# A change to a kernel

A Trainium2 kernel in raw Bass. Each change is traced through the code before it is run; then its result is given, and at the end why.

## The inputs

From the reference program:

~~~python
D_MODEL = 1024
BATCH = 1
SEQ = 256
DEPTH = 2
DEC_BATCH = 8
DEC_SEQ = 1
PAST_LEN = 1024
PAGE_SIZE = 128
N_EVEN = (DEPTH + 1) // 2
N_ODD = DEPTH // 2
MIX_WIDTH = D_MODEL
CONV_CH = MIX_WIDTH // 2
CONV_GROUPS = 8
CONV_W = 3
SGU_CH = MIX_WIDTH // 2
SGU_GROUPS = 4
SGU_GROUP_CH = SGU_CH // SGU_GROUPS
CHUNK = 128
N_HEADS = 16
HEAD_DIM = MIX_WIDTH // N_HEADS
N_KV_HEADS = 4
GROUP = N_HEADS // N_KV_HEADS
ROPE_DIM = HEAD_DIM // 4
ROPE_THETA = 500000.0
IDX_HEADS = 8
IDX_DIM = 64
IDX_ROPE_DIM = IDX_DIM // 4
TOPK_MAX = 256
Q_BLOCK = 64
D_FF = 256 * ((8 * D_MODEL // 3 + 255) // 256)
N_EXPERTS = 8
TOP_K = 2
D_EXPERT = D_MODEL
ALPHA = (2 * DEPTH) ** 0.25
BETA = (8 * DEPTH) ** -0.25
LN_EPS = 1e-5
EVEN_IN = 3 * CONV_CH + 2 * SGU_CH
EVEN_SPLITS = [CONV_CH, 2 * CONV_CH, 3 * CONV_CH, 3 * CONV_CH + SGU_CH]
Q_END = N_HEADS * HEAD_DIM
K_END = Q_END + N_KV_HEADS * HEAD_DIM
V_END = K_END + N_KV_HEADS * HEAD_DIM
QI_END = V_END + IDX_HEADS * IDX_DIM
~~~

The reference program's inputs, by name, type and shape:

~~~text
x_prompt: float32 [1, 256, 1024]
x_sample: float32 [8, 1, 1024]
cache_k: float32 [1, 80, 128, 4, 64]
cache_v: float32 [1, 80, 128, 4, 64]
cache_kidx: float32 [1, 80, 128, 64]
state_conv: float32 [1, 8, 2, 512]
page_table: int32 [8, 8]
ln1_g: float32 [2, 1024]
ln1_b: float32 [2, 1024]
ln2_g: float32 [2, 1024]
ln2_b: float32 [2, 1024]
w_in_even: float32 [1, 1024, 2560]
conv_w: float32 [1, 3, 512]
sgu_ln_g: float32 [1, 512]
sgu_ln_b: float32 [1, 512]
sgu_w: float32 [1, 4, 128, 128]
sgu_b: float32 [1, 4, 128]
w_out_even: float32 [1, 1024, 1024]
ffn_w1: float32 [1, 1024, 2816]
ffn_w3: float32 [1, 1024, 2816]
ffn_w2: float32 [1, 2816, 1024]
w_in_odd: float32 [1, 1024, 2120]
w_out_odd: float32 [1, 1024, 1024]
router_w: float32 [1, 1024, 8]
router_b: float32 [1, 8]
moe_w1: float32 [1, 8, 1024, 1024]
moe_w3: float32 [1, 8, 1024, 1024]
moe_w2: float32 [1, 8, 1024, 1024]
~~~

## The kernel

This version passes the check below. Parts that the changes do not touch are left out, as marked.

~~~python
from contextlib import ExitStack
import numpy as np
import concourse.bass as bass
from concourse import mybir
F32 = mybir.dt.float32
I32 = mybir.dt.int32
U32 = mybir.dt.uint32
ALU = mybir.AluOpType
ACT = mybir.ActivationFunctionType
AX = mybir.AxisListType.X
P = 128
D = 1024
KD = D // P
TP, TS = 256, 8
T = TP + TS
CH = 512
# ... lines 17 to 19 left out
CAP = 96
WIDE = 128
ROUNDS = -(-(TP + TS) // CAP)
MAXP = NE + 6
# ... lines 24 to 32 left out
NSLOT = 6
# ... lines 34 to 37 left out
class Count:
    def __init__(self, sem):
        self.sem, self.base, self.k, self.phase = sem, 0, 0, 0
    def inc(self, ins, by=1):
        ins.then_inc(self.sem, by)
        self.k += by
        return self.base + self.k
    def enter(self, i, per):
        self.start, self.per = self.base + self.k, per
        self.base, self.k, self.phase = self.start + i * per, 0, self.start
    def leave(self, n):
        assert self.k == self.per, (self.k, self.per)
        self.base, self.k = 0, self.start + n * self.per
        self.phase = 0
def build(nc, x_cols, cache_k, cache_v, cache_kidx, state_conv, state_cols, vec_cols, page_table,
# ... lines 53 to 57 left out
    with ctx:
# ... lines 59 to 61 left out
        def sem(name):
            return ctx.enter_context(nc.semaphore(name))
# ... lines 64 to 71 left out
        cache = sb("cache", [P, 2048])
        square = sb("square", [P, 5, P])
# ... lines 74 to 121 left out
        fin = sb("fin", [P, 3, 16])
# ... lines 123 to 127 left out
        before = square[:, 3, :]
        all1 = square[:, 4, :]
        ps = [ctx.enter_context(nc.psum_tensor(f"ps{i}", [P, 512], F32)) for i in range(8)]
# ... lines 131 to 160 left out
        tail = hT[:, 17:22, :].rearrange("p c t -> p (c t)")
# ... lines 162 to 171 left out
        xrow = flat(hT)[:, 0:3072].rearrange("p (t d) -> p t d", t=3)
# ... lines 173 to 182 left out
        lfin = spare[:, 500:516]
        sgate = spare[0:8, 520:584].rearrange("p (k s) -> p k s", k=2)
# ... lines 185 to 188 left out
        olast = flat(yT)[:, 0:CH]
# ... lines 190 to 208 left out
        res = scr[:, :].rearrange("p (t k d) -> p t k d", t=3, k=2)
# ... lines 210 to 216 left out
        slab_in = [sem(f"slab_in{s}") for s in range(NSLOT + 1)]
# ... lines 218 to 242 left out
        ge_done, tally_done, key_read = sem("ge_done"), sem("tally_done"), sem("key_read")
        qw_done = sem("qw_done")
        k_in = [sem(f"k_in{i}") for i in range(2)]
        v_in = [sem(f"v_in{i}") for i in range(2)]
        k_mm = sem("k_mm")
        smax_done, sexp_done = sem("smax_done"), sem("sexp_done")
        spt_done, spt_copied, sv_done, om_done = sem("spt_done"), sem("spt_copied"), sem("sv_done"), sem("om_done")
# ... lines 250 to 256 stand in the diff
        chosen, counted, passes_ready = sem("chosen"), sem("counted"), sem("passes_ready")
        sel_ready, sel_done, sel_copied = sem("sel_ready"), sem("sel_done"), sem("sel_copied")
        xg_in, rowk_ready, gb_in = sem("xg_in"), sem("rowk_ready"), sem("gb_in")
        list_ready, xq_t, xq_copied = sem("list_ready"), sem("xq_t"), sem("xq_copied")
        k_used, m_used, w13_done, w2_done = sem("k_used"), sem("m_used"), sem("w13_done"), sem("w2_done")
        gated, h_done, h_t, h_copied, o_free = sem("gated"), sem("h_done"), sem("h_t"), sem("h_copied"), sem("o_free")
        res_in = [sem(f"res_in{t}") for t in range(3)]
        zeros_ready, rows_cleared = sem("zeros_ready"), sem("rows_cleared")
        own_ready, sum_done, lpart, lfold = sem("own_ready"), sem("sum_done"), sem("lpart"), sem("lfold")
        fvar, fstd, final_ready = sem("fvar"), sem("fstd"), sem("final_ready")
# ... lines 267 to 278 left out
        G_UP = G_EOUT + KD
# ... lines 280 to 284 left out
        def tiles_at(i):
            return (0, 3, 6, 8, 12, 14, 16)[i] if isinstance(i, int) else 3 * i - 2
        def rows_at(i):
            return CAP * i if isinstance(i, int) and i < 4 else CAP * i + WIDE - CAP
        def home(s, i):
            return (s - (min(i, 3) if isinstance(i, int) else 3)) % (NSLOT + 1)
        def moe_slab(s, i):
            where = slot[home(s, i)][:, :] if home(s, i) < NSLOT else seventh
            if s < 4:
                return where.rearrange("p (k w n) -> p k w n", k=2, w=2)
            return where.rearrange("p (k n) -> p k n", k=4)
# ... lines 296 to 299 left out
        def _(sp):
            last = [None] * NSLOT
            def slot_free(s, value):
                if last[s] is not None:
                    sp.wait_ge(group_done, last[s])
                last[s] = value
            def load(s, dst, src):
                sp.dma_start(dst, src).then_inc(slab_in[s], 16)
            w = w_in_even[0].rearrange(kdim, p=P)
            for n, (s, c) in enumerate(zip(S_EIN, EIN_ORDER)):
# ... lines 310 to 318 left out
                else:
                    if n == 1:
                        sp.wait_ge(first_in, 16)
                    else:
                        sp.wait_ge(slab_in[S_EIN[n - 2]], 16)
# ... lines 324 to 361 left out
            load(S_OIN[2], slab(S_OIN[2], KD, 512), w[:, :, 1024:1536])
            for c in range(2):
                slot_free(S_OIN[3 + c], G_OIN + 14 + 4 * c)
                v = slab(S_OIN[3 + c], KD, 512)
                for i in range(4):
                    for a in range(2):
                        src = 512 * c + 256 * a + 64 * i
                        load(S_OIN[3 + c], v[:, :, P * i + 64 * a:P * i + 64 * a + 64], w[:, :, src:src + 64])
# ... lines 370 to 372 left out
            sp.dma_start(tail[:, 0:682], c_tail[:, :]).then_inc(mask_in, 16)
# ... lines 374 to 376 left out
            load_keys(0)
            load_keys(2)
            for c, s in enumerate(S_OOUT):
                slot_free(s, G_OOUT + 4 * (c + 1))
                for half in range(2):
                    v = slab(s, KD, 512)[64 * half:64 * half + 64]
                    for j in range(2):
                        src = w_out_odd[0, 512 * j + 256 * half:512 * j + 256 * half + 256, 512 * c:512 * c + 512]
                        load(s, v[:, 4 * j:4 * j + 4, :], src.rearrange("(i d) n -> d i n", d=64))
            def load_expert(s, e, i):
                if s < 4:
                    for w, src in enumerate((moe_w1[0], moe_w3[0])):
# ... lines 389 to 396 stand in the diff
                elif s == 4:
                    sp.wait_ge(m_used, i + 1)
                else:
                    sp.wait_ge(w13_done if s == 3 else w2_done, tiles_at(i + 1))
            sp.wait_ge(z_copied, 2)
            sp.dma_start(conv_p[0, 0], zrow[0:2, :]).then_inc(even_stored, 16)
# ... lines 403 to 421 left out
            sp.wait_ge(so_done, 1)
            for s in range(4):
                load_expert(s, 0, 0)
            for s in (4, 5):
                slot_free(s, None)
                load_expert(s, 0, 0)
            sp.wait_ge(passes_ready, 1)
            many = sp.value_load(npass[0:1, 0:1], min_val=1, max_val=MAXP - 7)
            sp.wait_ge(list_ready, 1)
            def next_expert(i):
                e = sp.value_load(qlist[0:1, i:i + 1] if isinstance(i, int) else qlist[0:1, bass.ds(i, 1)],
                                  min_val=0, max_val=2 * NE - 1) % NE
                for s in range(NSLOT):
                    if not isinstance(i, int) or i > 3:
                        used(s, i - 1)
                    elif s:
                        used(s - 1, i - 1)
                    elif i > 1:
                        used(5, i - 2)
                    load_expert(s, e, i)
            next_expert(1)
            for i in range(2, 6):
                next_expert(i)
            with sp.Fori(6, many + 7) as i:
# ... lines 446 to 451 stand in the diff
                sp.dma_start(y_s[:, 0, 256 * j:256 * j + 256], ys[32 * j:32 * j + 8, :]).then_inc(y_stored, 16)
            for stored, n in ((even_stored, 3), (state_stored, 1), (kv_stored, 6), (y_stored, 6)):
                sp.wait_ge(stored, 16 * n)
        @block.gpsimd
        def _(pool):
            pool.memset(ones[:], 1.0 / D).then_inc(pool_consts, 1)
            pool.memset(one8[:], 1.0).then_inc(pool_consts, 1)
            pool.iota(iota24[:], pattern=[[0, 3], [1, 8]], base=0, channel_multiplier=0,
                      allow_small_or_imprecise_dtypes=True).then_inc(pool_consts, 1)
            pool.iota(iotac[:], pattern=[[1, CAP]], base=1, channel_multiplier=0,
# ... lines 462 to 473 left out
            pool.affine_select(out=wsT, in_=wsT, pattern=[[0, 4], [1, P]], compare_op=ALU.is_ge, fill=0.0,
                               base=0, channel_multiplier=-1).then_inc(causal_w, 1)
            pool.dma_start(conv_s[0, :, 0, :], str_[1:16:2, :]).then_inc(state_stored, 16)
            pool.wait_ge(slab_in[S_EIN[1]], 16)
# ... lines 478 to 542 left out
            for a, v in enumerate((ln2_g, ln2_b)):
                pool.dma_start(cache[:, D * a:D * a + D], v[1:2, :].to_broadcast([P, D])).then_inc(gb_in, 16)
            for a, v in enumerate((ln1_g, ln1_b)):
                pool.dma_start(gbc[a], v[1:2, :].to_broadcast([P, D])).then_inc(gb_in, 16)
            pool.wait_ge(rows_cleared, 16)
            pool.wait_ge(rowk_ready, 1)
            for t in range(3):
                m = P if t < 2 else 8
                pool.wait_ge(xhat_done, t + 1)
                for k in range(2):
                    pool.indirect_dma_start(out=r_rows, out_offset=bass.IndirectOffsetOnAxis(
                                                ap=rowk[0:m, t, k:k + 1].bitcast(U32), axis=0),
                                            in_=xrow[0:m, t, :], in_offset=None).then_inc(rows_stored, 16)
            pool.wait_ge(rows_stored, 96)
            pool.dma_start(xg[0:CAP], r_rows[CAP:2 * CAP, :]).then_inc(xg_in, 16)
            pool.dma_start(fold4, c_comb[:, NE:NE + P]).then_inc(gb_in, 16)
            for a, v in enumerate((ln2_g, ln2_b)):
                for j in range(4):
                    pool.dma_start(lgb[32 * j:32 * j + 32, a, :],
                                   v[1:2, 256 * j:256 * j + 256].to_broadcast([32, 256])).then_inc(gb_in, 16)
            def rows_of(i, n):
                return r_rows[rows_at(i):rows_at(i) + n, :] if isinstance(i, int) else r_rows[bass.ds(rows_at(i), n), :]
            def one_pass(i, nt, fetch=CAP):
                pool.wait_ge(xq_t, 2 * i + 4)
                pool.dma_start(xg[0:fetch], rows_of(i + 2, fetch)).then_inc(xg_in, 16)
                pool.wait_ge(o_free, tiles_at(i + 1))
                rows = rows_of(i, 32 * nt).rearrange("(t p) n -> p t n", p=32)
                for j in range(4):
                    pool.dma_start(rows[:, :, 256 * j:256 * j + 256],
                                   orow[32 * j:32 * j + 32, 0:nt]).then_inc(rows_stored, 16)
            one_pass(0, 3, THIN)
            one_pass(1, 3, WIDE)
            one_pass(2, 2, THIN)
            one_pass(3, 4, THIN)
            one_pass(4, 2)
            one_pass(5, 2)
            pool.wait_ge(passes_ready, 1)
            many = pool.value_load(npass[0:1, 0:1], min_val=1, max_val=MAXP - 7)
# ... lines 581 to 594 stand in the diff
            loads = [Count(s) for s in slab_in]
            got = [0]
            def arrived(s, by=16):
                loads[s].k += by
                pe.wait_ge(slab_in[s], loads[s].base + loads[s].k)
            def bank():
                g = done.base + done.k
# ... lines 602 to 604 left out
            def group(lhs, rhs, n, m=P, ready=None, mid=None):
                out = bank()[0:m, 0:T]
                for k in range(n):
# ... lines 608 to 611 left out
                    mm = pe.matmul(out, lhs(k), rhs(k), start=(k == 0), stop=(k == n - 1))
                done.inc(mm)
# ... lines 614 to 738 left out
            for i in range(2):
                for pair in range(2):
# ... lines 741 to 743 left out
                    for j in range(2):
                        c = 4 * i + 2 * pair + j
                        first = (lambda k: (group_free, G_UP + 2 * k + 2)) if c == 0 else None
# ... lines 747 to 771 left out
            def dots(u):
                t, c0 = u // 2, 2 * (u % 2)
                L = P * (t + 1)
# ... lines 775 to 881 left out
            def logits(u):
                t, c0 = u // 4, 2 * (u % 4)
                L = P * (t + 1)
# ... lines 885 to 1001 left out
            for t in range(4):
                m = 8 if t == 2 else P
                out = ps[6][0:m, 320 + 8 * t:328 + 8 * t]
                last = min(t, 2)
# ... lines 1006 to 1023 left out
            for u in range(3):
                pe.wait_ge(sel_copied, (1, 1, 2)[u])
# ... lines 1026 to 1030 left out
            many = pe.value_load(npass[0:1, 0:1], min_val=1, max_val=MAXP - 7)
# ... lines 1032 to 1037 left out
            def gate_up(i, nt, cap=None):
                base, cap = tiles_at(i), cap or 32 * nt
                first = isinstance(i, int) and i == 0
                pe.wait_ge(xq_copied, 1 if first else 2 * i + 2)
                for k in range(KD):
# ... lines 1043 to 1046 left out
                    for t in range(nt):
# ... lines 1048 to 1052 left out
                        if k == KD - 1:
                            mm.then_inc(w13_done, 1)
                    if k in (1, 3, 5):
                        mm.then_inc(k_used, 1)
            def turn_hidden(i, nt, t):
                base = tiles_at(i)
                turned = (3, 7, 3) if nt < 4 else (2, 3, 2, 3)
                pe.wait_ge(h_done, base + (t + 1 if nt < 4 else max(t + 1, 3 + t % 2)))
                if t >= 2:
                    pe.wait_ge(h_copied, base + t - 1)
# ... lines 1063 to 1065 left out
            def one_pass(i, nt, after):
                base = tiles_at(i)
                def down(t, m):
                    if m % 4 == 0:
                        pe.wait_ge(h_copied, base + t + 1)
                    for j in range(4):
                        mm = pe.matmul(ps[4 + t][32 * j:32 * j + 32, 0:256],
                                       hTs[:, t, m % 2, 32 * (m // 2):32 * (m // 2) + 32],
                                       moe_slab(4 + m // 4, i)[:, m % 4, 256 * j:256 * j + 256], start=(m == 0), stop=(m == KD - 1))
                    return mm
                gate_up(i, nt)
                if not isinstance(i, int) or i:
                    pe.wait_ge(o_free, tiles_at(i))
                turn_hidden(i, nt, 0)
                turn_hidden(i, nt, 1)
                pe.wait_ge(xg_in, 16 * (i + 1))
                rows_t(after)
# ... lines 1083 to 1097 stand in the diff
                turn_hidden(i, 2, 0)
                pe.wait_ge(sel_ready, 4)
                for t in range(3):
                    m = P if t < 2 else 8
                    mm = pe.transpose(ps[0][:, P * t:P * t + m], share[0:m, t].rearrange("p h s -> p (h s)"),
                                      square[0:m, 0, 0:m])
                mm.then_inc(sel_done, 1)
                turn_hidden(i, 2, 1)
                def down(m, half):
                    return pe.matmul(ps[4 + half][64 * half:64 * half + 64, :], hTl[:, m % 2, m // 2, :],
                                     moe_slab(4 + m // 4, i)[:, m % 4, 512 * half:512 * half + 512],
                                     start=(m == 0), stop=(m == KD - 1))
                def bank_of(t, half):
                    return ps[2 * t + half][:, :]
                def own_sum(t):
                    for half in range(2):
                        pe.matmul(bank_of(t, half), ident, xrow[:, t, 512 * half:512 * half + 512], start=True, stop=False)
                def last_sum(t):
                    for half in range(2):
                        mm = pe.matmul(bank_of(t, half), shareT[64 * half:64 * half + 64, P * t:P * t + P],
                                       olast[64 * half:64 * half + 64, :],
# ... lines 1119 to 1156 stand in the diff
            one_pass(1, 3, THIN)
            one_pass(2, 2, WIDE)
            one_pass(3, 4, THIN)
            one_pass(4, 2, THIN)
# ... lines 1161 to 1167 stand in the diff
            last_pass(many + 6)
        @block.scalar
        def _(act):
            act.wait_ge(first_in, 16)
            act.dma_start(square[:], c_square.rearrange("a p q -> p a q")).then_inc(consts_in, 16)
            norms, cen = [0], [0]
            def squares(n, src, ready):
# ... lines 1175 to 1177 left out
            def open_norm(raw, scaled, g0, g, b):
                act.mul(scaled[:, :, T], vec[:, g:g + KD], -1.0)
                act.copy(scaled[:, :, T + 1], vec[:, b:b + KD])
                for c in range(KD):
                    act.wait_ge(group_free, g0 + c + 1)
                    act.activation(sqT[:, c, :], raw[:, c, :], ACT.Square).then_inc(sq_done, 1)
                    act.activation(scaled[:, c, 0:T], raw[:, c, :], ACT.Identity,
                                   scale=vec[:, g + c:g + c + 1]).then_inc(rg_done, 1)
            def norm(n, dst, src, g, b, between=None):
                norms[0] += 1
                act.wait_ge(var_done, norms[0])
                act.activation(rstd[:], var[:], ACT.Sqrt, bias=eps[:, 0:1]).then_inc(std_done, 1)
                for c in range(n):
                    cen[0] += 1
                    act.wait_ge(centred, cen[0])
                    act.activation(dst[:, c, :], src[:, c, :], ACT.Identity, scale=vec[:, g + c:g + c + 1],
                                   bias=vec[:, b + c:b + c + 1]).then_inc(x_ready, 1)
                    if between:
                        between(c)
            def silus(m):
                if m < 2:
                    act.wait_ge(fold_done, 2 * m + 1)
                    act.activation(silu[:, m, :], silu[:, m, :], ACT.Silu,
                                   bias=fc[:, 4 * m + 1:4 * m + 2]).then_inc(silu_done, 1)
# ... lines 1202 to 1223 left out
            def bias_qi(i):
                act.wait_ge(fold_done, 4 + i + 1)
                act.activation(hT[:, QI + i, :], hT[:, QI + i, :], ACT.Identity,
                               bias=fc[:, 2 * i + 1:2 * i + 2]).then_inc(biased, 1)
# ... lines 1228 to 1230 left out
            def evac(i, dst):
                act.wait_ge(group_done, G_OIN + i + 1)
                act.copy(dst, ps[(G_OIN + i) % NB][:, 0:T]).then_inc(group_free, 1)
            def relus(u):
                L = P * (u // 2 + 1)
                for half in range(2):
# ... lines 1237 to 1241 left out
                    act.activation(rel[half][:, :, 0:L], src, ACT.Relu, scale=0.125).then_inc(rel_done, 1)
# ... lines 1243 to 1255 left out
            for i in range(KD):
# ... lines 1257 to 1260 left out
                if i == 2:
                    act.wait_ge(sdots_done, 1)
                    for half in range(2):
                        act.activation(relB[:, 512 * half:512 * half + 512], ps[5 + half][:, :], ACT.Relu,
                                       scale=0.125).then_inc(srel_done, 1)
                    act.activation(relB[:, 1024:1040], ps[7][:, 256:272], ACT.Relu, scale=0.125).then_inc(srel_done, 1)
# ... lines 1267 to 1280 left out
            def exps(u, half):
                L = P * (u // 4 + 1)
                act.wait_ge(lg_read, 2 * u + half + 1)
                for c in range(2):
                    col = 4 * (u % 4) + 2 * c + half
                    row_ = S[u % 2][:, half, c, 0:L]
                    ins = act.activation(row_, row_, ACT.Exp, bias=stat[:, col:col + 1],
                                         accum_out=stat[:, 16 + col:17 + col])
                ins.then_inc(exp_done, 1)
            def probs_by_key(u, half):
# ... lines 1291 to 1295 left out
                act.copy(PT[v % 3][:, 0:n], ps[6][:, 0:n]).then_inc(pt_copied, 1)
# ... lines 1297 to 1305 left out
            for u in range(8):
# ... lines 1307 to 1314 left out
                if u == 3:
                    act.wait_ge(smax_done, 1)
                    act.activation(SS, SS, ACT.Exp, bias=sst[:, 2:3], accum_out=sst[:, 3:4]).then_inc(sexp_done, 1)
# ... lines 1318 to 1322 left out
                if u == 5:
                    act.wait_ge(spt_done, 2)
                    act.copy(PTs[0:8, 8, :], ps[3][0:8, 0:P]).then_inc(spt_copied, 1)
            heads_out(7)
            act.activation(tstd, eps[:, 0:1].to_broadcast([P, 3]), ACT.Sqrt)
            for c in range(KD):
                if c == KD - 1:
                    act.wait_ge(l_done, 1)
                    act.copy(lsb, ps[6][:, 0:T]).then_inc(l_copied, 1)
# ... lines 1332 to 1334 left out
                act.copy(xrow[0:8, 2, P * c:P * c + P], ps[TURN[c % 3]][0:8, 2 * P:3 * P]).then_inc(xt_copied, 1)
            act.wait_ge(tvar_done, 3)
            act.activation(tstd, mv[:, :, 1], ACT.Sqrt, bias=eps[:, 0:1]).then_inc(tstd_done, 1)
            act.wait_ge(tscale_done, 1)
            act.wait_ge(xt_copied, KD)
            for t in range(3):
                m = P if t < 2 else 8
                act.activation(xrow[0:m, t, :], xrow[0:m, t, :], ACT.Identity, scale=tscale[0:m, t:t + 1],
                               bias=nbias[0:m, t:t + 1]).then_inc(xhat_done, 1)
            for a in range(2):
                act.wait_ge(sel_done, a + 1)
                act.copy(hmid[:, 2 * a:(2, 3)[a], :].rearrange("p u n -> p (u n)"),
                         ps[(3, 7)[a]][:, 0:(512, 256)[a]]).then_inc(sel_copied, 1)
# ... lines 1348 to 1351 left out
            many = act.value_load(npass[0:1, 0:1], min_val=1, max_val=MAXP - 7)
            def silus_of(i, nt):
                base = tiles_at(i)
                for t in range(nt):
                    act.wait_ge(w13_done, base + t + 1)
                    if t >= 2:
                        act.wait_ge(h_done, base + t - 1)
                    act.activation(silug[:, t % 2, :], ps[t][:, 0:256], ACT.Silu).then_inc(gated, 1)
            def one_pass(i, nt):
                base = tiles_at(i)
                turned = (3, 7, 3) if nt < 4 else (2, 3, 2, 3)
                silus_of(i, nt)
                for t in range(nt):
                    act.wait_ge(h_t, base + t + 1)
                    act.copy(hTs[:, t].rearrange("p h q -> p (h q)"), ps[turned[t]][:, 0:256]).then_inc(h_copied, 1)
# ... lines 1367 to 1372 left out
            with act.Fori(6, many + 6) as i:
                one_pass(i, 3)
            silus_of(many + 6, 2)
            act.activation(tstd, eps[:, 0:1].to_broadcast([P, 3]), ACT.Sqrt)
            base = tiles_at(many + 6)
            for t in range(2):
                act.wait_ge(h_t, base + t + 1)
                act.copy(hTl[:, :, :, 32 * t:32 * t + 32],
                         ps[(3, 7)[t]][:, 0:256].rearrange("p (h j s) -> p h j s", h=2, j=4)).then_inc(h_copied, 1)
# ... lines 1382 to 1394 stand in the diff
        def _(dve):
            V = nc.vector
            chain = Count(dchain)
            free = Count(group_free)
            norms = [0]
            def mark(ins):
                return chain.inc(ins)
            def link(ins):
                dve.wait_ge(dchain, chain.inc(ins))
            def filled(ahead=0):
                dve.wait_ge(group_done, free.base + free.k + 1 + ahead)
                return ps[(free.phase + free.k + ahead) % NB]
            def residual(n, out, x):
                for c in range(n):
                    free.inc(V.scalar_tensor_tensor(out=out[:, c, :], in0=x[:, c, :], scalar=ALPHA,
                                                    in1=filled()[:, 0:T], op0=ALU.mult, op1=ALU.add))
            folds, parts = [0], [0]
            def fold_a(i, dst):
                b = filled()
                link(V.tensor_copy(fc[:, 2 * i:2 * i + 2], b[:, T:T + 2]))
                free.inc(V.scalar_tensor_tensor(out=dst, in0=mean[:], scalar=fc[:, 2 * i:2 * i + 1],
# ... lines 1416 to 1423 left out
            def open_norm(src, first, step):
# ... lines 1425 to 1431 left out
                V.tensor_tensor(var[:], ps[5][:, 0:T], var[:], ALU.subtract).then_inc(var_done, 1)
                fold_a(0, first)
                less = lambda c: mark(V.tensor_tensor(src[:, c, :], src[:, c, :], mean[:], ALU.subtract))
                at = [less(0), less(1)]
# ... lines 1436 to 1438 left out
                for c in range(KD):
                    if c + 2 < KD:
                        at.append(less(c + 2))
                    dve.wait_ge(dchain, at[c])
                    V.tensor_tensor(src[:, c, :], src[:, c, :], rstd[:], ALU.mult).then_inc(centred, 1)
                    step(c)
            def norm(n, src):
                norms[0] += 1
                scale = float(KD // n)
# ... lines 1448 to 1450 left out
                V.scalar_tensor_tensor(out=var[:], in0=ps[5][:, 0:T], scalar=scale, in1=var[:],
                                       op0=ALU.mult, op1=ALU.subtract).then_inc(var_done, 1)
                dve.wait_ge(std_done, norms[0])
                link(V.reciprocal(rstd[:], rstd[:]))
                at = [mark(V.tensor_tensor(src[:, 0, :], src[:, 0, :], mean[:], ALU.subtract))]
                for c in range(n):
                    if c + 1 < n:
                        at.append(mark(V.tensor_tensor(src[:, c + 1, :], src[:, c + 1, :], mean[:], ALU.subtract)))
                    dve.wait_ge(dchain, at[c])
# ... lines 1460 to 1462 left out
            for row in range(4):
                ins = V.memset(strip[32 * row:32 * row + 1, row % 2:row % 2 + 1], 1.0)
            ins.then_inc(strip_ready, 1)
# ... lines 1466 to 1507 left out
            for t in range(2):
                ins = V.tensor_copy(vtok[:, t, :], ps[6 + t][:, :])
# ... lines 1510 to 1598 left out
            def weigh(u):
                t, c0 = u // 2, 2 * (u % 2)
                L = P * (t + 1)
# ... lines 1602 to 1614 left out
            def select(t, rounds):
                L = P * (t + 1)
# ... lines 1617 to 1677 left out
            def masked_logits(u):
                t = u // 4
                L = P * (t + 1)
# ... lines 1681 to 1749 left out
            for j in range(2):
                ins = V.tensor_copy(yT[:, 4 * j:4 * j + 4, TP:T],
# ... lines 1752 to 1754 left out
            def part(c):
                dve.wait_ge(xt_copied, c + 1)
                for t in range(3):
                    m = P if t < 2 else 8
                    ins = V.bn_stats(bnp[0:m, t, 6 * c:6 * c + 6], xrow[0:m, t, P * c:P * c + P])
# ... lines 1760 to 1843 left out
            for k in range(2):
                link(V.tensor_tensor(tmp8b[:], tmp8[:], choice[:, k], ALU.mult))
                link(V.tensor_reduce(out=rowf[:, k, :], in_=tmp8b[:], axis=AX, op=ALU.add))
                ins = V.tensor_copy(rowk[:, :, k], rowf[:, k, :])
            ins.then_inc(rowk_ready, 1)
            def rows_by_channel(banks, base, cap):
                for a in range(2):
                    dve.wait_ge(xq_t, base + a + 1)
                    for c in range(4 * a, 4 * a + 4):
                        ins = V.tensor_scalar(xgT[:, cap * c:cap * c + cap], ps[banks[a]][:, cap * (c % 4):cap * (c % 4) + cap],
                                              vec[:, V_LN1G + 8 + c:V_LN1G + 9 + c], vec[:, V_LN1B + 8 + c:V_LN1B + 9 + c],
                                              ALU.mult, ALU.add)
                    ins.then_inc(xq_copied, 1)
# ... lines 1857 to 1868 left out
            for c in range(KD):
                ins = V.tensor_scalar(xgT[:, CAP * c:CAP * c + CAP].rearrange("p (u s) -> p u s", u=3),
# ... lines 1871 to 1873 left out
                if c % 4 == 3:
                    ins.then_inc(xq_copied, 1)
# ... lines 1876 to 1879 left out
            dve.wait_ge(rows_stored, 96)
            dve.wait_ge(gb_in, 64)
# ... lines 1882 to 1888 left out
            def one_pass(i, nt, after):
                base = tiles_at(i)
                for t in range(nt):
                    dve.wait_ge(gated, base + t + 1)
                    V.tensor_tensor(hmid[:, t, :], silug[:, t % 2, :], ps[t][:, 256:512], ALU.mult).then_inc(h_done, 1)
                rows_by_channel((0, 1), 2 * i + 2, after)
                dve.wait_ge(rows_stored, 96 + 64 * i)
                for t in range(nt):
                    dve.wait_ge(w2_done, base + t + 1)
                    V.tensor_copy(orow[:, t, :], ps[4 + t][:, 0:256]).then_inc(o_free, 1)
# ... lines 1899 to 1907 left out
            mark(V.tensor_tensor(ggate, gate[:, 2:4, :], lgate, ALU.subtract))
            link(V.tensor_tensor(lsum, lgate[:, 0, :], lgate[:, 1, :], ALU.add))
            for k in range(2):
                mark(V.tensor_scalar(sgate[:, k, :], square[0:8, 0, 0:32], ggate[0:8, k, 2:3], None, ALU.mult))
# ... lines 1912 to 1920 left out
            many = dve.value_load(npass[0:1, 0:1], min_val=1, max_val=MAXP - 7)
            with dve.Fori(6, many + 6) as i:
                one_pass(i, 3, CAP)
            tail = Count(tchain)
            then = lambda ins: dve.wait_ge(tchain, tail.inc(ins))
            def own(t):
                a, b = res[:, t, 0, :], res[:, t, 1, :]
                dve.wait_ge(res_in[t], 32)
                then(V.scalar_tensor_tensor(out=a, in0=a, scalar=ggate[:, 0, t:t + 1], in1=xrow[:, t, :],
# ... lines 1930 to 1972 stand in the diff
            then(V.reciprocal(lfin[:, 11:12], lfin[:, 10:11]))
            V.scalar_tensor_tensor(out=ys, in0=ys, scalar=lfin[:, 11:12], in1=lgb[:, 1, :],
                                   op0=ALU.mult, op1=ALU.add).then_inc(final_ready, 1)
def constants():
    square = np.zeros((5, P, P), np.float32)
    square[0] = np.eye(P)
    for h in (0, 64):
        for i in range(8):
            square[1, h + i + 8, h + i] = -1.0
            square[1, h + i, h + i + 8] = 1.0
    square[2] = np.roll(np.eye(P), 64, axis=0)
    square[3] = np.triu(np.ones((P, P)), 1)
    square[4] = 1.0
# ... lines 1986 to 2000 left out
    for half in range(2):
# ... lines 2002 to 2005 left out
    tail = np.zeros((P, 682), np.float32)
# ... lines 2007 to 2009 left out
    first = (row % 16).astype(np.uint32) << np.uint32(28)
    first = np.where(row % 16 >= 8, first ^ np.uint32(0x80000000), first ^ np.uint32(0xFFFFFFFF)).astype(np.uint32)
# ... lines 2012 to 2035 left out
def kernel(**inputs):
# ... lines 2037 to 2040 left out
    rows = np.concatenate([given["x_prompt"][0], given["x_sample"][:, 0]], 0)
# ... lines 2042 to 2061 left out
~~~

## The check

Each version is built for the chip and then run in the instruction-level simulator with its race detector on. The run must end, and the outputs must be finite and agree with the reference within bounds. A version can fail by a data race, a semaphore race, a deadlock, NaN or inf, wrong values, a read of memory that it has not written, or a refusal by the build. The simulator fills memory that was never written with NaN and refuses most reads of bytes that still belong to an earlier tile.

## Change 1, to the kernel above

~~~diff
--- before.py
+++ after.py
@@ -250,7 +250,8 @@
         so_t, so_done = sem("so_t"), sem("so_done")
         route_in, route_done, gate_e = sem("route_in"), sem("route_done"), sem("gate_e")
         xt_t, xt_copied, rows_stored = sem("xt_t"), sem("xt_copied"), sem("rows_stored")
-        passes_stored = sem("passes_stored")
+        xhat1_done, gained, final1_ready, nbias1_done = (sem("xhat1_done"), sem("gained"), sem("final1_ready"),
+                                                         sem("nbias1_done"))
         wr_ready, wr_t, wr_copied = sem("wr_ready"), sem("wr_t"), sem("wr_copied")
         part_read, tvar_done, tstd_done, tscale_done = sem("part_read"), sem("tvar_done"), sem("tstd_done"), sem("tscale_done")
         l_done, l_copied, xhat_done = sem("l_done"), sem("l_copied"), sem("xhat_done")
@@ -389,8 +390,11 @@
                         rows = src[bass.ds(e, 1), 256 * s:256 * s + 256, :]
                         load(home(s, i), moe_slab(s, i)[:, :, w, :], rows.rearrange("e (k p) n -> p (e k) n", p=P))
                 else:
-                    rows = moe_w2[0][bass.ds(e, 1), CH * (s - 4):CH * (s - 4) + CH, :]
-                    load(home(s, i), moe_slab(s, i), rows.rearrange("e (k p) n -> p (e k) n", p=P))
+                    for half in range(2):
+                        at = CH * (s - 4) + CH // 2 * half
+                        rows = moe_w2[0][bass.ds(e, 1), at:at + CH // 2, :]
+                        load(home(s, i), moe_slab(s, i)[:, 2 * half:2 * half + 2, :],
+                             rows.rearrange("e (k p) n -> p (e k) n", p=P))
             def used(s, i):
                 if s < 3:
                     sp.wait_ge(k_used, 3 * i + s + 1)
@@ -446,6 +450,8 @@
                 next_expert(i)
             for t in range(2):
                 sp.wait_ge(final_ready, t + 1)
+                if t == 1:
+                    sp.wait_ge(final1_ready, 1)
                 sp.dma_start(y_p[0, P * t:P * t + P, :], res[:, t, 0, :]).then_inc(y_stored, 16)
             sp.wait_ge(final_ready, 3)
             for j in range(4):
@@ -581,14 +587,19 @@
             with pool.Fori(6, many + 6) as i:
                 one_pass(i, 3)
             pool.wait_ge(rows_stored, 96 + 64 * (many + 6))
-            pool.wait_ge(w13_done, tiles_at(many + 6) + 1)
-            pool.sem_inc(passes_stored, 1)
             for t in range(3):
                 m = P if t < 2 else 8
+                if t == 1:
+                    pool.wait_ge(k_used, 3 * many + 21)
                 for k in range(2):
                     pool.indirect_dma_start(out=res[0:m, t, k, :], out_offset=None, in_=r_rows,
                                             in_offset=bass.IndirectOffsetOnAxis(
                                                 ap=rowk[0:m, t, k:k + 1].bitcast(U32), axis=0)).then_inc(res_in[t], 16)
+            a = res[:, 1, 0, 512:D]
+            pool.wait_ge(xhat1_done, 1)
+            pool.tensor_tensor(a, a, cache[:, 512:D], ALU.mult).then_inc(gained, 1)
+            pool.wait_ge(gained, 1)
+            pool.tensor_tensor(a, a, cache[:, D + 512:2 * D], ALU.add).then_inc(final1_ready, 1)
         @block.tensor
         def _(pe):
             done = Count(group_done)
@@ -1083,15 +1094,19 @@
                 arrived(home(4, i))
                 for t in range(nt):
                     for m in range(4):
+                        if t == 0 and m == 2:
+                            arrived(home(4, i))
                         mm = down(t, m)
                     if t + 2 < nt:
                         turn_hidden(i, nt, t + 2)
                 mm.then_inc(m_used, 1)
-                arrived(home(5, i))
-                for t in range(nt):
-                    for m in range(4, KD):
-                        mm = down(t, m)
-                    mm.then_inc(w2_done, 1)
+                for first in (4, 6):
+                    arrived(home(5, i))
+                    for t in range(nt):
+                        for m in range(first, first + 2):
+                            mm = down(t, m)
+                        if first == 6:
+                            mm.then_inc(w2_done, 1)
             def last_pass(i):
                 gate_up(i, 2, CAP)
                 pe.wait_ge(o_free, tiles_at(i))
@@ -1119,38 +1134,36 @@
                                        start=False, stop=True)
                     mm.then_inc(sum_done, 1)
                 pe.wait_ge(h_copied, tiles_at(i) + 2)
-                arrived(home(4, i))
-                for m in range(4):
-                    for half in range(2):
-                        mm = down(m, half)
-                mm.then_inc(m_used, 1)
-                arrived(home(5, i))
-                for m in range(4, KD):
+                for m in range(KD):
+                    if m % 2 == 0:
+                        arrived(home(4 + m // 4, i))
+                    if m == 6:
+                        pe.wait_ge(sel_copied, 3)
+                        for t in range(2):
+                            pe.wait_ge(own_ready, t + 1)
+                            own_sum(t)
+                        pe.wait_ge(gb_in, 208)
+                        pe.wait_ge(res_in[2], 32)
+                        for n, (lhs, rows) in enumerate(((square[0:8, 0, 0:32], xrow[0:8, 2, :]),
+                                                         (sgate[:, 0, :], res[0:8, 2, 0, :]),
+                                                         (sgate[:, 1, :], res[0:8, 2, 1, :]))):
+                            for j in range(4):
+                                pe.matmul(ps[6][32 * j:32 * j + 32, 0:256], lhs, rows[:, 256 * j:256 * j + 256],
+                                          start=(n == 0), stop=False)
                     for half in range(2):
                         mm = down(m, half)
                         if m == KD - 1:
                             mm.then_inc(w2_done, 1)
-                pe.wait_ge(sel_copied, 3)
-                pe.wait_ge(own_ready, 1)
-                own_sum(0)
+                    if m == 3:
+                        mm.then_inc(m_used, 1)
                 pe.wait_ge(o_free, tiles_at(i) + 2)
                 last_sum(0)
-                pe.wait_ge(gb_in, 208)
-                for n, (lhs, rows) in enumerate(((square[0:8, 0, 0:32], xrow[0:8, 2, :]), (sgate[:, 0, :], res[0:8, 2, 0, :]),
-                                                 (sgate[:, 1, :], res[0:8, 2, 1, :]))):
-                    if n == 1:
-                        pe.wait_ge(res_in[2], 32)
-                    for j in range(4):
-                        mm = pe.matmul(ps[6][32 * j:32 * j + 32, 0:256], lhs, rows[:, 256 * j:256 * j + 256],
-                                       start=(n == 0), stop=False)
+                last_sum(1)
                 for j in range(4):
                     at = slice(64 * (j // 2), 64 * (j // 2) + 64)
                     mm = pe.matmul(ps[6][32 * j:32 * j + 32, 0:256], shareT[at, 2 * P:2 * P + 32],
                                    olast[at, 256 * (j % 2):256 * (j % 2) + 256], start=False, stop=True)
                 mm.then_inc(sum_done, 1)
-                pe.wait_ge(own_ready, 2)
-                own_sum(1)
-                last_sum(1)
                 pe.wait_ge(lpart, 1)
                 pe.matmul(ps[7][:, 16:18], fold4, lfin[:, 6:8], start=True, stop=True).then_inc(lfold, 1)
             one_pass(0, 3, CAP)
@@ -1161,7 +1174,7 @@
             one_pass(5, 2, CAP)
             with pe.Fori(6, many + 6) as i:
                 for s in range(NSLOT):
-                    loads[home(s, i)].enter(i - 6, 32 if s < 4 else 16)
+                    loads[home(s, i)].enter(i - 6, 32)
                 one_pass(i, 3, CAP)
                 for s in range(NSLOT):
                     loads[home(s, i)].leave(many)
@@ -1382,13 +1395,15 @@
             act.wait_ge(sel_done, 3)
             act.copy(shareT[:, 0:T], ps[0][:, 0:T]).then_inc(sel_copied, 1)
             act.wait_ge(rows_stored, 96 + 64 * (many + 6))
-            for half in range(2):
-                act.wait_ge(w2_done, base + half + 1)
-                at = slice(64 * half, 64 * half + 64)
-                act.copy(olast[at, :], ps[4 + half][at, :]).then_inc(o_free, 1)
+            act.wait_ge(w2_done, base + 1)
+            act.copy(olast[0:64, :], ps[4][0:64, :]).then_inc(o_free, 1)
             for t in range(2):
                 act.wait_ge(fvar, t + 1)
                 act.activation(fin[:, t, 14:15], fin[:, t, 13:14], ACT.Sqrt, bias=eps[:, 0:1]).then_inc(fstd, 1)
+            act.wait_ge(nbias1_done, 1)
+            for half in (1, 0):
+                act.activation(res[:, 1, 0, 512 * half:512 * half + 512], ps[2 + half][:, :], ACT.Identity,
+                               scale=fin[:, 1, 15:16], bias=lfin[:, 14:15]).then_inc(xhat1_done, 1)
             act.wait_ge(fvar, 3)
             act.activation(lfin[:, 10:11], lfin[:, 9:10], ACT.Sqrt, scale=-1.0, bias=eps[:, 0:1]).then_inc(fstd, 1)
         @block.vector
@@ -1930,43 +1945,48 @@
                                             op0=ALU.mult, op1=ALU.add))
                 V.scalar_tensor_tensor(out=xrow[:, t, :], in0=b, scalar=ggate[:, 1, t:t + 1], in1=a,
                                        op0=ALU.mult, op1=ALU.add).then_inc(own_ready, 1)
-            def centre(t):
-                dve.wait_ge(sum_done, 1 + 2 * t)
+            def spread(t):
+                dve.wait_ge(sum_done, 1 + t)
                 for h in range(2):
                     ins = V.bn_stats(fin[:, t, 6 * h:6 * h + 6], ps[2 * t + h][:, :])
                 then(ins)
                 V.bn_aggr(fin[:, t, 12:14], fin[:, t, 0:12]).then_inc(fvar, 1)
-                dve.wait_ge(fvar, t + 1)
-                for h in range(2):
-                    tail.inc(V.scalar_tensor_tensor(out=res[:, t, 0, 512 * h:512 * h + 512], in0=ps[2 * t + h][:, :],
-                                                    scalar=fin[:, t, 12:13], in1=cache[:, 512 * h:512 * h + 512],
-                                                    op0=ALU.subtract, op1=ALU.mult))
-            def scale(t):
-                a = res[:, t, 0, :]
-                dve.wait_ge(fstd, t + 1)
-                then(V.reciprocal(fin[:, t, 15:16], fin[:, t, 14:15]))
-                V.scalar_tensor_tensor(out=a, in0=a, scalar=fin[:, t, 15:16], in1=cache[:, D:2 * D],
-                                       op0=ALU.mult, op1=ALU.add).then_inc(final_ready, 1)
             base = tiles_at(many + 6)
             for t in range(2):
                 dve.wait_ge(gated, base + t + 1)
                 V.tensor_tensor(hmid[:, t, :], silug[:, t % 2, :], ps[t][:, 256:512], ALU.mult).then_inc(h_done, 1)
             own(0)
             own(1)
-            centre(0)
-            dve.wait_ge(sum_done, 2)
+            dve.wait_ge(rows_stored, 96 + 64 * (many + 6))
+            dve.wait_ge(w2_done, base + 2)
+            V.tensor_copy(olast[64:128, :], ps[5][64:128, :]).then_inc(o_free, 1)
+            spread(0)
+            spread(1)
+            dve.wait_ge(fstd, 2)
+            then(V.reciprocal(fin[:, 0:2, 15:16], fin[:, 0:2, 14:15]))
+            V.scalar_tensor_tensor(out=lfin[:, 14:15], in0=fin[:, 1, 12:13], scalar=-1.0, in1=fin[:, 1, 15:16],
+                                   op0=ALU.mult, op1=ALU.mult).then_inc(nbias1_done, 1)
+            dve.wait_ge(sum_done, 3)
             then(V.tensor_copy(ys, ps[6][:, 0:256]))
             then(V.bn_stats(lfin[:, 0:6], ys))
             then(V.bn_aggr(lfin[:, 6:8], lfin[:, 0:6]))
             V.scalar_tensor_tensor(out=lfin[:, 7:8], in0=lfin[:, 6:7], scalar=lfin[:, 6:7], in1=lfin[:, 7:8],
                                    op0=ALU.mult, op1=ALU.add).then_inc(lpart, 1)
-            scale(0)
-            centre(1)
+            for h in range(2):
+                ins = V.scalar_tensor_tensor(out=res[:, 0, 0, 512 * h:512 * h + 512], in0=ps[h][:, :],
+                                             scalar=fin[:, 0, 12:13], in1=cache[:, 512 * h:512 * h + 512],
+                                             op0=ALU.subtract, op1=ALU.mult)
+            then(ins)
+            V.scalar_tensor_tensor(out=res[:, 0, 0, :], in0=res[:, 0, 0, :], scalar=fin[:, 0, 15:16], in1=cache[:, D:2 * D],
+                                   op0=ALU.mult, op1=ALU.add).then_inc(final_ready, 1)
             dve.wait_ge(lfold, 1)
             then(V.tensor_copy(lfin[:, 12:14], ps[7][:, 16:18]))
             V.scalar_tensor_tensor(out=lfin[:, 9:10], in0=lfin[:, 12:13], scalar=lfin[:, 12:13], in1=lfin[:, 13:14],
                                    op0=ALU.mult, op1=ALU.subtract).then_inc(fvar, 1)
-            scale(1)
+            a = res[:, 1, 0, 0:512]
+            dve.wait_ge(xhat1_done, 2)
+            then(V.tensor_tensor(a, a, cache[:, 0:512], ALU.mult))
+            V.tensor_tensor(a, a, cache[:, D:D + 512], ALU.add).then_inc(final_ready, 1)
             then(V.scalar_tensor_tensor(out=ys, in0=ys, scalar=lfin[:, 12:13], in1=lgb[:, 0, :],
                                         op0=ALU.subtract, op1=ALU.mult))
             dve.wait_ge(fstd, 3)
~~~

### Trace

1. Hunks in order.
 - Semaphores: `passes_stored` goes; `xhat1_done`, `gained`, `final1_ready`, `nbias1_done` come.
 - `load_expert`, s = 4, 5: one load becomes two halves on `slab_in[home(s, i)]`.
 - SP final store: t = 1 also waits for `final1_ready`.
 - Pool: the wait on `w13_done` and the `passes_stored` increment go; a `k_used` wait precedes gathers t = 1, 2; two `tensor_tensor` on `res[:, 1, 0, 512:D]` are added.
 - PE: `one_pass` and `last_pass` take the w2 slabs in halves; `own_sum` and the sample-row sums move inside the down loop; the Fori `per` becomes 32.
 - ACT: copies only the first `olast` half and normalises tile 1.
 - DVE: copies the second `olast` half; `spread` replaces `centre`/`scale`.

2. Slab counts. Per pass, s < 4 issues two loads (w = 0, 1), 32 in all. Slots 4 and 5 now issue two, also 32. `arrived(home(4, i))` runs before the m loop and again at `t == 0 and m == 2`: 2 × 16. Slot 5 gets one per `first`: 2 × 16. `enter(i - 6, 32)` matches the `leave` assertion. In `last_pass`, m = 0, 2 wait on slot 4 and m = 4, 6 on slot 5, again 32 each.

3. Can one half's wait be met by the other half? Both DMAs increment the same semaphore by 16, and both can be in flight together. The Trainium skill's DMA page says that two DMAs in flight sharing one semaphore can fill an intermediate count between them, so that `wait sem ≥ 16` passes before the first has landed. After the first `arrived`, PE reads `[:, m % 4, ...]` for m = 0, 1 only, the first half. The wait is base+16 while the total reaches base+32. That is the pattern of a semaphore race if the checker models partial increments. The passing code, though, has the same kind of stream: for s < 4, w1 and w3 go as two DMAs on one `slab_in`, and the `gate_up` wait lines are left out (1043 to 1046). They may wait per 32 only.

4. Are there printed precedents with partial waits? `load(S_OIN[3 + c], ...)` issues eight DMAs on one semaphore; the PE's waits are unseen. `arrived(s, by=16)` has a `by` parameter, so callers do take whole sums elsewhere, which suggests `arrived(..., 32)` for the w1/w3 pair. SP's `sp.wait_ge(slab_in[S_EIN[n - 2]], 16)` belongs to single loads. `gb_in` has many DMAs in flight: `dve.wait_ge(gb_in, 64)` follows four loads, yet `fold4` and eight `lgb` loads come later on the same semaphore.

5. Is anything ordering those `gb_in` loads after the 64? The Pool issues `fold4` only after `pool.wait_ge(rows_stored, 96)`. So the passing program has, in print, `dve.wait_ge(gb_in, 64)` that `fold4`'s increment could help fill, unless that wait or an unseen line orders them. Likewise `rows_stored` 96 precedes further increments only after waits. `xg_in` waits 16·(i+1) are paced by `xq_t`. The `gb_in` case is accepted by the check, so same-queue DMAs on one semaphore appear to be taken as counted in issue order there. That supports, without proving, acceptance of the halves, both issued by SP on one queue.

6. `used` for slots: slot 4's buffer is released by `m_used` after all m < 4; slot 5's by `w2_done` after `first == 6`. `mm` in `one_pass` increments `w2_done` once per t, nt in all. In `last_pass`, m = 7 increments for both halves: 2. `m_used` fires at m == 3.

7. Pool gathers. `res` is a view of `scr`, whose other uses are partly hidden. The old guard was `w13_done >= tiles_at(many + 6) + 1`, so `res` overlaps something that `gate_up` or an earlier step of the last pass reads. Now t = 0 goes after `rows_stored` alone, and t = 1, 2 after `k_used >= 3*many + 21`. Passes 0 to many+5 give 3·(many+6) = 3·many+18; the last pass gives three more, at k = 1, 3, 5, for 3·many+21. So t = 1 waits until k = 5 of the last `gate_up`. What t = 0 lands on (res[:, 0], 2048 columns) sits on lines left out.

8. Does t = 0 conflict with `xgT` or `hTs`? Waiting `rows_stored >= 96 + 64*(many+6)` means that every pass through many+5 has stored its rows, so its down matmuls, `hTs` and `orow` reads are over. Last-pass data remain, among them `xgT` (CAP·8 = 768 columns), `silug`, `hmid`, `hTl`. A guard placed at t = 1 by `k_used` at k = 5 fits a buffer whose last-read part lies in t = 1's range; k = 6, 7 of `xgT` would have to lie elsewhere. The declarations are not printed, so this stays open. The removed `passes_stored` has no printed waiter apart from the deleted increment; hidden waiters cannot be seen, but an undefined name would be a Python error.

9. PE order in `last_pass`. `own_sum(0)` writes banks 0, 1; `own_sum(1)` banks 2, 3; the sample sums bank 6. Bank 0 was read by ACT's `shareT` copy: `sel_copied >= 3`. Banks 0 and 1 gate data are read by DVE `hmid` before `own`, so `own_ready` covers them. Bank 3 held `turn_hidden` t = 0, and ACT's copy is covered by `h_copied` tiles_at+2. Bank 7 likewise. Bank 6 held down t = 2 of a pass with nt = 3, evacuated under the earlier `o_free` wait. Banks 4 and 5 hold the open down groups; `start` in another bank leaves them alone.

10. Deadlock? At m = 6 PE waits for `own_ready` 2, which needs `res_in[0]` and `res_in[1]`, Pool after `k_used`, already past. DVE `own` precedes its `w2_done` wait. `own_ready` comes before `w2_done`; no cycle. `gb_in` 208 = 4 + 1 + 8 loads, 13 × 16. `sgate` is made by DVE before `many`; its read is ordered after `own_ready` by DVE's order plus marks, where `tail` waits only cover `tchain`. Formerly `own_ready` 1 stood before it too.

11. `sum_done`: `last_sum(0)` gives 1, `last_sum(1)` gives 2, samples 3. `spread(t)` waits 1 + t; ys waits 3. `o_free` is now incremented by ACT (half 0) and DVE (half 1), unordered; PE waits only for base+2, the total, so no intermediate value is waited on. `olast` is read after it. ACT reads bank 4, DVE bank 5. `olast` rides on `yT`; both writers wait `rows_stored`.

12. ACT tail. `fvar` 1, 2 come from `spread`; `fstd` 2 precedes the DVE reciprocal, which writes fin 15 for both; `then` waits. `nbias1_done` follows. ACT reads fin[:,1,15] and lfin 14 after it. Is fin[:,1,12] visible to DVE for nbias? `fstd >= 2` implies `fvar` 2. The old wait on `fvar` in DVE went, with `fstd` standing for it.

13. ACT writes `res[:, 1, 0, 512:]` first, `xhat1_done` 1, then Pool works on 512:D; the lower half gives 2 for DVE. DVE's `own(1)` read that region before `own_ready`, which reaches ACT through PE `sum_done`, DVE, `nbias1_done`. ACT reads banks 2, 3 after `spread(1)`; DVE then uses 6, 0, 1, 7: distinct banks. `lfin` 500:516 has 16 columns, and 14 was unused in print. Pool operands are SBUF only, legal.

14. Pool reads `cache` gains, loaded on `gb_in`, with no `gb_in` wait in print by Pool. The chain ACT ← DVE `nbias1_done` ← `sum_done` ← PE, and PE waited `gb_in >= 208` at m = 6 before `last_sum`. That closes it. DVE's reads follow the same path.

15. `final_ready`: 1 (tile 0), 2 (tile 1 low half), 3 samples; all on DVE. Two DVE increments with a wait on 1 between: the increments are in order on the queue. DVE's STT after `then(ins)` waits for both halves by total. SP waits 2 and `final1_ready`. The bank-7 fold and ACT's third `fstd` follow `fvar` 3. ACT waits on Pool never; no cycle.

16. Weighing: the semaphores, banks and joins close. The riskiest places are the halves sharing a semaphore (step 3), tempered by step 5, and the early t = 0 gather over unseen storage. The `k_used` guard looks matched to the storage but cannot be confirmed. A pass is forecast; failing that, a race over `res` storage comes first.

Verdict before the run: it passes the check (chance of passing: 69 in 100).

### Result

The version failed with a semaphore race.

~~~text
SemaphoreRace: PE (I-3060) waits for semaphore $112 slab_in4 >= 192, which can be met by SP (I-255) (incremented it to 192) and also by SP (I-256) (incremented it to 208): on hardware the wait may pass after either.
~~~

## Trying a fix

Step 3 found it: `slab_in4` is reached by I-255 at 192, one half, and by I-256 at 208, the other, while PE I-3060 waits for 192. Every w2 half-wait has this slip. First halves need semaphores of their own to keep the split.

~~~diff
--- before.py
+++ after.py
@@ -216,4 +216,5 @@
         first_in = sem("first_in")
         slab_in = [sem(f"slab_in{s}") for s in range(NSLOT + 1)]
+        w2_half = [sem(f"w2_half{s}") for s in range(3)]
         pool_consts, causal_w = sem("pool_consts"), sem("causal_w")
         group_done = sem("group_done")
@@ -394,6 +395,7 @@
                         at = CH * (s - 4) + CH // 2 * half
                         rows = moe_w2[0][bass.ds(e, 1), at:at + CH // 2, :]
-                        load(home(s, i), moe_slab(s, i)[:, 2 * half:2 * half + 2, :],
-                             rows.rearrange("e (k p) n -> p (e k) n", p=P))
+                        landed = slab_in[home(s, i)] if half else w2_half[home(s, i) % 3]
+                        sp.dma_start(moe_slab(s, i)[:, 2 * half:2 * half + 2, :],
+                                     rows.rearrange("e (k p) n -> p (e k) n", p=P)).then_inc(landed, 16)
             def used(s, i):
                 if s < 3:
@@ -605,8 +607,13 @@
             done = Count(group_done)
             loads = [Count(s) for s in slab_in]
+            w2_parts = [Count(s) for s in w2_half]
             got = [0]
             def arrived(s, by=16):
                 loads[s].k += by
                 pe.wait_ge(slab_in[s], loads[s].base + loads[s].k)
+            def half_arrived(s):
+                part = w2_parts[s % 3]
+                part.k += 16
+                pe.wait_ge(part.sem, part.base + part.k)
             def bank():
                 g = done.base + done.k
@@ -1092,5 +1099,5 @@
                 pe.wait_ge(xg_in, 16 * (i + 1))
                 rows_t(after)
-                arrived(home(4, i))
+                half_arrived(home(4, i))
                 for t in range(nt):
                     for m in range(4):
@@ -1102,5 +1109,5 @@
                 mm.then_inc(m_used, 1)
                 for first in (4, 6):
-                    arrived(home(5, i))
+                    (half_arrived if first == 4 else arrived)(home(5, i))
                     for t in range(nt):
                         for m in range(first, first + 2):
@@ -1137,5 +1144,5 @@
                 for m in range(KD):
                     if m % 2 == 0:
-                        arrived(home(4 + m // 4, i))
+                        (arrived if m % 4 else half_arrived)(home(4 + m // 4, i))
                     if m == 6:
                         pe.wait_ge(sel_copied, 3)
@@ -1175,8 +1182,12 @@
             with pe.Fori(6, many + 6) as i:
                 for s in range(NSLOT):
-                    loads[home(s, i)].enter(i - 6, 32)
+                    loads[home(s, i)].enter(i - 6, 32 if s < 4 else 16)
+                    if s >= 4:
+                        w2_parts[home(s, i) % 3].enter(i - 6, 16)
                 one_pass(i, 3, CAP)
                 for s in range(NSLOT):
                     loads[home(s, i)].leave(many)
+                    if s >= 4:
+                        w2_parts[home(s, i) % 3].leave(many)
             last_pass(many + 6)
         @block.scalar
~~~

First halves count on `w2_half`, second halves on `slab_in` as whole slabs did before. Homes sharing a `w2_half` never have two unwaited halves: each later load follows `m_used`, `w13_done` or `w2_done` from after the earlier wait. In the loop homes 1 and 2 stay apart, 16 per pass. Three more semaphores may exceed the budget, and the early gather into `res[:, 0]` may still race; both lower the odds. Chance of passing: 70 in 100.

The patched version passed the check.

The pass confirms that the halves now arrive on separate counts and that the early gather into `res[:, 0]` raised no race in the check; the patched version was not run on a chip. This cures the fault: the split, its half-slab waits and the prefetch stay, at the price of three semaphores. "Every w2 half-wait has this slip" is too wide: the second-half waits took the sum of both halves.

## Why change 1 failed

By the Trainium skill's DMA page, increments of a later DMA can fill an earlier one's count on a shared semaphore. The second half's increment was ordered neither after PE's wait nor after the first half's increment. Before the change one DMA per w2 slab met one wait, and `m_used` or `w2_done` held back the slot's next load. A chip would be harmed: PE could read weights that have not landed (not run).

The trace in hindsight. Step 3 reached the fault, with the page that decides it, and step 5 talked it away. Step 5 took `dve.wait_ge(gb_in, 64)` as a precedent and concluded that DMAs of one queue "appear to be taken as counted in issue order", while itself granting that an unseen line might order them. The DMA page says the opposite: completion is not FIFO per issuing engine.

The printed change was enough: two adjacent `load` calls without a wait, one semaphore, and a wait for base+16 of base+32. Step 2's totals are right, but a matching total says nothing about the intermediate value. Printed waits such as `dve.wait_ge(res_in[t], 32)` take the sum of both gathers, which is the safe form. Step 16's "the semaphores, banks and joins close" is therefore false, and so is its ranking of a race over `res` storage as the first thing to fail. Step 15 also has three wrong details, none of which bears on the failure. Only the second half's instruction increments `tchain`, so the first half is covered by the engine's order and not by a total. The bank-7 fold comes before `fvar` 3, because DVE waits for `lfold` before that increment. ACT does wait on Pool, through `rows_stored`, although this closes no cycle.

Step 7's open question is answered as far as the check goes: the patched version keeps the t = 0 gather without the `w13_done` wait, and it passed.

To carry over. When one load is split into DMAs on a shared semaphore, check every wait for less than the sum of those in flight together: issue order on one queue does not make the partial count mean the first part has landed.
